# A change to a kernel

A Trainium2 kernel in Tile. Each change is traced through the code before it is run; then its result is given, and at the end why.

## The inputs

From the reference program:

~~~python
D_MODEL = 1024
BATCH = 1
SEQ = 1024
DEPTH = 1
D_INNER = 2 * D_MODEL
D_ATTN = D_INNER // 2
D_SSM = D_INNER - D_ATTN
SB_HEAD_DIM = 64
SB_HEADS = D_ATTN // SB_HEAD_DIM
SSM_HEAD_DIM = 64
SSM_HEADS = D_SSM // SSM_HEAD_DIM
SSM_GROUPS = 2
SSM_STATE = 128
CONV_WIDTH = 4
SSD_CHUNK = 128
Q_BLOCK = 128
NORM_EPS = 1e-6
D_XBC = D_SSM + 2 * SSM_GROUPS * SSM_STATE
D_PROJ = 4 * D_ATTN + D_XBC + SSM_HEADS + D_SSM
DT_MIN = 1e-3
DT_MAX = 1e-1
kernel_name = "hybrid_stickbreak_ssd_layer"
_drawn_inputs = setup_inputs
def setup_inputs(seed: int = 0) -> dict:
    key = jax.random.key(seed)
    ks = jax.random.split(key, 16)
    f = jnp.float32
    nrm = jax.random.normal
    x = nrm(ks[0], (BATCH, SEQ, D_MODEL), f)
    c = nrm(ks[1], (BATCH, D_MODEL), f)
    w_ada = nrm(ks[2], (DEPTH, D_MODEL, 3 * D_MODEL), f) * D_MODEL ** -0.5
    b_ada = 0.02 * nrm(ks[3], (DEPTH, 3 * D_MODEL), f)
    norm_in_gain = 1.0 + 0.1 * nrm(ks[4], (DEPTH, D_MODEL), f)
    w_in = nrm(ks[5], (DEPTH, D_MODEL, D_PROJ), f) * D_MODEL ** -0.5
    conv_w = nrm(ks[6], (DEPTH, CONV_WIDTH, D_XBC), f) * CONV_WIDTH ** -0.5
    conv_b = 0.02 * nrm(ks[7], (DEPTH, D_XBC), f)
    dt0 = jnp.exp(jax.random.uniform(ks[8], (DEPTH, SSM_HEADS), f, math.log(DT_MIN), math.log(DT_MAX)))
    dt_bias = dt0 + jnp.log(-jnp.expm1(-dt0))
    a_log = jnp.log(jax.random.uniform(ks[9], (DEPTH, SSM_HEADS), f, 1.0, 16.0))
    d_skip = 1.0 + 0.1 * nrm(ks[10], (DEPTH, SSM_HEADS), f)
    sb_norm_gain = 1.0 + 0.1 * nrm(ks[11], (DEPTH, D_ATTN), f)
    ssm_norm_gain = 1.0 + 0.1 * nrm(ks[12], (DEPTH, D_SSM), f)
    w_out = nrm(ks[13], (DEPTH, D_INNER, D_MODEL), f) * D_INNER ** -0.5
    norm_f_gain = 1.0 + 0.1 * nrm(ks[14], (D_MODEL,), f)
    return {"x": x, "c": c, "w_ada": w_ada, "b_ada": b_ada, "norm_in_gain": norm_in_gain,
            "w_in": w_in, "conv_w": conv_w, "conv_b": conv_b, "dt_bias": dt_bias,
            "a_log": a_log, "d_skip": d_skip, "sb_norm_gain": sb_norm_gain,
            "ssm_norm_gain": ssm_norm_gain, "w_out": w_out, "norm_f_gain": norm_f_gain}
def setup_inputs(seed=0):
    import zlib
    import numpy as np
    out = dict(_drawn_inputs(seed))
    spreads = {}
    factors = {'conv_b': 7.982, 'd_skip': 4.35}
    for name, (base, spread) in spreads.items():
        noise = np.random.default_rng([zlib.crc32(name.encode()), seed]).standard_normal(out[name].shape)
        drawn = base * np.exp(spread * noise) if base else spread * noise
        out[name] = jnp.asarray(drawn.astype(out[name].dtype))
    for name, factor in factors.items():
        out[name] = (out[name] * factor).astype(out[name].dtype)
    return out
~~~

## The kernel

This version passes the check below.

~~~python
from contextlib import ExitStack
import concourse.bass as bass
import concourse.tile as tile
from concourse import mybir
from concourse.masks import make_identity
from concourse._compat import with_exitstack
F32 = mybir.dt.float32
F32R = mybir.dt.float32r
AF = mybir.ActivationFunctionType
ALU = mybir.AluOpType
AX = mybir.AxisListType
P = 128
S = 1024
D = 1024
KT = 8
TB = 8
HALF = 512
DP = 6672
EPS = 1e-6
C_Q, C_K, C_V, C_Z, C_XBC, C_DT, C_ZS = 0, 1024, 2048, 3072, 4096, 5632, 5648
@with_exitstack
def hybrid_layer_kernel(
    ctx: ExitStack,
    tc: tile.TileContext,
    x: bass.AP,
    c: bass.AP,
    w_ada: bass.AP,
    b_ada: bass.AP,
    norm_in_gain: bass.AP,
    w_in: bass.AP,
    conv_w: bass.AP,
    conv_b: bass.AP,
    dt_bias: bass.AP,
    a_log: bass.AP,
    d_skip: bass.AP,
    sb_norm_gain: bass.AP,
    ssm_norm_gain: bass.AP,
    w_out: bass.AP,
    norm_f_gain: bass.AP,
    out: bass.AP,
):
    nc = tc.nc
    V, A, G, T, SP = nc.vector, nc.scalar, nc.gpsimd, nc.tensor, nc.sync
    cp = ctx.enter_context(tc.tile_pool(name="cp", bufs=1))
    hp = ctx.enter_context(tc.tile_pool(name="hp", bufs=1))
    wp = ctx.enter_context(tc.tile_pool(name="wp", bufs=2))
    sp = ctx.enter_context(tc.tile_pool(name="sp", bufs=2))
    dr = ctx.enter_context(tc.tile_pool(name="dr", bufs=1, space=bass.MemoryType.DRAM))
    pj = ctx.enter_context(tc.tile_pool(name="pj", bufs=3, space=bass.MemoryType.PSUM))
    pz = ctx.enter_context(tc.tile_pool(name="pz", bufs=2, space=bass.MemoryType.PSUM))
    pt = ctx.enter_context(tc.tile_pool(name="pt", bufs=2, space=bass.MemoryType.PSUM))
    pv = ctx.enter_context(tc.tile_pool(name="pv", bufs=1, space=bass.MemoryType.PSUM))
    uid = [0]
    def mk(pool, tag, shape, dtype=F32, bufs=None):
        uid[0] += 1
        kw = {} if bufs is None else {"bufs": bufs}
        return pool.tile(shape, dtype, tag=tag, name=f"{tag}_{uid[0]}", **kw)
    def const(name, shape, dtype=F32):
        return cp.tile(shape, dtype, tag=name, name=name)
    def big(dtype=F32):
        return mk(sp, "big", [P, S], dtype, bufs=8)
    def bank(pool, tag):
        return mk(pool, tag, [P, HALF])
    rows = mk(sp, "cbm", [P, 2, P], bufs=2)[:, 0, :]
    SP.dma_start(rows[0:8, :], c.rearrange("o (k p) -> (o k) p", p=P))
    SP.dma_start(rows[8:24, :], b_ada[:, 0:2048].rearrange("o (k p) -> (o k) p", p=P))
    SP.dma_start(rows[24:32, :], norm_in_gain.rearrange("o (k p) -> (o k) p", p=P))
    ident = const("ident", [P, P])
    make_identity(nc, ident)
    ones = const("ones", [P, P])
    G.memset(ones, 1.0)
    eps_t = const("eps_t", [P, 2])
    G.memset(eps_t[:, 0:1], EPS)
    G.memset(eps_t[:, 1:2], 4.0 * EPS)
    pr = bank(pv, "pv")
    T.transpose(pr[:, :32], rows[0:32, :], ident[0:32, 0:32])
    cols = const("cols", [P, P])
    V.tensor_copy(cols[:, 0:32], pr[:, :32])
    cact = const("cact", [P, 8])
    A.activation(cact, cols[:, 0:8], AF.Tanh, scale=0.5)
    V.scalar_tensor_tensor(cact, cact, 1.0, cols[:, 0:8], op0=ALU.add, op1=ALU.mult)
    V.tensor_scalar_mul(cact, cact, 0.5)
    def late_consts():
        tri = const("tri", [P, P])
        G.affine_select(out=tri, in_=ones, compare_op=ALU.is_ge, fill=0.0, base=0,
                        pattern=[[1, P]], channel_multiplier=-1)
        tmp4 = mk(sp, "st", [P, 4, P], bufs=2)
        trigt = tmp4[:, 0, :]
        G.affine_select(out=trigt, in_=ones, compare_op=ALU.is_gt, fill=0.0, base=0,
                        pattern=[[-1, P]], channel_multiplier=1)
        rowb = tmp4[:, 1, :]
        G.dma_start(rowb[0:48, :], conv_w.rearrange("o t (k p) -> (o t k) p", p=P))
        G.dma_start(rowb[48:60, :], conv_b.rearrange("o (k p) -> (o k) p", p=P))
        G.dma_start(rowb[60:68, :], sb_norm_gain.rearrange("o (k p) -> (o k) p", p=P))
        G.dma_start(rowb[68:76, :], ssm_norm_gain.rearrange("o (k p) -> (o k) p", p=P))
        dsk = const("dsk", [8, 2])
        G.dma_start(dsk, d_skip.rearrange("o (k e) -> (o k) e", e=2))
        dtb = const("dtb", [P, 16])
        G.dma_start(dtb, dt_bias.broadcast_to([P, 16]))
        alog = const("alog", [P, 16])
        G.dma_start(alog, a_log.broadcast_to([P, 16]))
        dsk_rows = tmp4[0:8, 2, :]
        V.tensor_copy(dsk_rows.rearrange("k (e r) -> k e r", e=2),
                      dsk.unsqueeze(2).broadcast_to([8, 2, 64]))
        pr = bank(pv, "pv")
        T.transpose(pr[:, :76], rowb[0:76, :], ident[0:76, 0:76])
        V.tensor_copy(cols[:, 32:108], pr[:, :76])
        pr = bank(pv, "pv")
        T.transpose(pr[:, :8], dsk_rows, ident[0:8, 0:8])
        dcol = const("dcol", [P, 8])
        V.tensor_copy(dcol, pr[:, :8])
        cw = const("cw", [P, 60])
        V.tensor_scalar_mul(cw, cols[:, 32:92], 0.5)
        aneg = const("aneg", [P, 16])
        A.activation(aneg, alog, AF.Exp)
        V.tensor_scalar_mul(aneg, aneg, -1.0)
        return tri, trigt, tmp4[:, 3, :], dtb, dcol, cw, aneg
    def run(gen):
        for _ in gen:
            pass
    def chain(*gens):
        for g_ in gens:
            yield from g_
    def weave(*parts, until_first=False):
        live = [[g_, tot, 0.0] for g_, tot in parts]
        head = live[0]
        while live if not until_first else head in live:
            it = min(live, key=lambda z: z[2] / z[1])
            try:
                it[2] += next(it[0])
            except StopIteration:
                live.remove(it)
    h_hi, h_lo = [None] * KT, [None] * KT
    def split_w(raw, hi_ap, lo_ap):
        A.copy(hi_ap, raw)
        G.tensor_tensor(lo_ap, raw, hi_ap.bitcast(F32), op=ALU.subtract)
    def wtile(dtype, tag):
        return mk(wp, tag, [P, S], dtype)
    last_w = [None]
    def load_f(col):
        raw = wtile(F32, "raw")
        last_w[0] = SP.dma_start(raw[:, :KT * P].rearrange("p (k f) -> p k f", f=P),
                                 w_in[0][:, col:col + P].rearrange("(k p) f -> p k f", p=P))
        return raw
    def split_f(raw):
        n = KT * P
        whi, wlo = wtile(F32R, "whi"), wtile(F32R, "wlo")
        split_w(raw[:, :n], whi[:, :n], wlo[:, :n])
        return whi, wlo
    def mm_f(ps, whi, wlo, k):
        ws = slice(k * P, (k + 1) * P)
        for n, (w, h) in enumerate(((whi, h_hi[k]), (whi, h_lo[k]), (wlo, h_hi[k]))):
            for b in range(2):
                T.matmul(ps[b], w[:, ws], h[:, b * HALF:(b + 1) * HALF],
                         start=(k == 0 and n == 0), stop=(k == KT - 1 and n == 2))
    def inproj_f(col, res):
        whi, wlo = split_f(load_f(col))
        ps = [bank(pj, "pj"), bank(pj, "pj")]
        for k in range(KT):
            mm_f(ps, whi, wlo, k)
            yield 1.3
        res.append(ps)
    def inproj_v(vc, with_dt, v_tiles, dt_raw):
        n = 272 if with_dt else 256
        wts = {}
        for k0, k1 in (((0, 3), (3, 6), (6, 8)) if with_dt else ((0, 4), (4, 8))):
            nk = k1 - k0
            if k0 < 6:
                raw, whi, wlo = wtile(F32, "raw"), wtile(F32R, "whi"), wtile(F32R, "wlo")
            else:
                raw, whi, wlo = big(), big(F32R), big(F32R)
            rv = raw[:, :nk * n].rearrange("p (k f) -> p k f", f=n)
            rs = slice(k0 * P, k1 * P)
            SP.dma_start(rv[:, :, :256], w_in[0][rs, C_V + vc * 256:C_V + (vc + 1) * 256]
                         .rearrange("(k p) f -> p k f", p=P))
            if with_dt:
                SP.dma_start(rv[:, :, 256:272], w_in[0][rs, C_DT:C_DT + 16]
                             .rearrange("(k p) f -> p k f", p=P))
            split_w(raw[:, :nk * n], whi[:, :nk * n], wlo[:, :nk * n])
            for k in range(k0, k1):
                wts[k] = (whi, wlo, slice((k - k0) * n, (k - k0 + 1) * n))
        for i in range(TB):
            ps = bank(pj, "pj")
            ts_ = slice(i * P, (i + 1) * P)
            for k in range(KT):
                whi, wlo, ws = wts[k]
                T.matmul(ps[:, :n], h_hi[k][:, ts_], whi[:, ws], start=(k == 0), stop=False)
                T.matmul(ps[:, :n], h_hi[k][:, ts_], wlo[:, ws], start=False, stop=False)
                T.matmul(ps[:, :n], h_lo[k][:, ts_], whi[:, ws], start=False, stop=(k == KT - 1))
            for j in range(2):
                A.copy(v_tiles[j][:, i * P:(i + 1) * P], ps[:, j * P:(j + 1) * P])
            if with_dt:
                V.tensor_tensor(dt_raw[:, i, :], ps[:, 256:272], dtb, op=ALU.add)
            yield 2.6
    def v_alloc():
        return [mk(sp, "v", [P, S], bufs=3) for _ in range(2)]
    xt = []
    ssq = const("ssq", [P, TB])
    rstd = const("rstd", [P, TB])
    for i in range(TB):
        t = big()
        SP.dma_start(t, x[0, i * P:(i + 1) * P, :])
        xt.append(t)
    def aw_tile(k, s):
        n = 2 * k + s
        if n < 8:
            tag = f"h{'hl'[s]}{7 - k}"
            return hp.tile([P, KT, P], F32, tag=tag, name=f"aw{n}")
        tag, bufs = (("bc", 4), ("v", 3), ("bc", 4), ("v", 3), ("bc", 4), ("v", 3), ("bc", 4), ("be", 3))[n - 8]
        return mk(sp, tag, [P, KT, P], bufs=bufs)
    aws = []
    first = []
    for k in range(KT):
        pair = []
        for s in range(2):
            aw = aw_tile(k, s)
            SP.dma_start(aw, w_ada[0][:, s * D + k * P:s * D + (k + 1) * P]
                         .rearrange("(k p) f -> p k f", p=P))
            pair.append(aw)
        aws.append(pair)
        if k < 2:
            first.append(load_f(C_XBC + (10 if k == 0 else 8) * P))
    for i in range(TB):
        junk = mk(sp, "om", [P, 1028], bufs=2)
        A.activation(junk[:, :S], xt[i], AF.Square, accum_out=ssq[:, i:i + 1])
        A.activation(rstd[:, i:i + 1], ssq[:, i:i + 1], AF.Sqrt, scale=1.0 / D, bias=eps_t[:, 0:1])
        V.reciprocal(rstd[:, i:i + 1], rstd[:, i:i + 1])
        V.tensor_scalar_mul(xt[i], xt[i], rstd[:, i:i + 1])
    shc = const("shc", [P, 8])
    gsc = const("gsc", [P, 8])
    for n in range(2):
        whi, wlo = mk(sp, "sq", [P, S], F32R, bufs=2), mk(sp, "be", [P, S], F32R, bufs=3)
        split_w(first[n], whi, wlo)
        first[n] = (whi, wlo)
    ps_c = [bank(pj, "pj"), bank(pj, "pj")]
    ps_b = [bank(pj, "pj"), bank(pz, "pz")]
    def modulate(k):
        pa = bank(pv, "pv")
        for kk in range(KT):
            T.matmul(pa[:, 1:2], aws[k][1][:, kk, :], cact[:, kk:kk + 1],
                     start=(kk == 0), stop=(kk == KT - 1))
        acc = mk(sp, "cd", [P, P], bufs=2)
        V.tensor_scalar_mul(acc, aws[k][0][:, 0, :], cact[:, 0:1])
        for kk in range(1, KT):
            V.scalar_tensor_tensor(acc, aws[k][0][:, kk, :], cact[:, kk:kk + 1], acc,
                                   op0=ALU.mult, op1=ALU.add)
        T.matmul(pa[:, 0:1], acc, ones[:, 0:1], start=True, stop=True)
        V.tensor_tensor(shc[:, k:k + 1], pa[:, 0:1], cols[:, 8 + k:9 + k], op=ALU.add)
        V.tensor_tensor(gsc[:, k:k + 1], pa[:, 1:2], cols[:, 16 + k:17 + k], op=ALU.add)
        V.tensor_scalar(gsc[:, k:k + 1], gsc[:, k:k + 1], 1.0, cols[:, 24 + k:25 + k],
                        op0=ALU.add, op1=ALU.mult)
        hh = hp.tile([P, S], F32R, tag=f"hh{k}", name=f"hh{k}")
        hl = hp.tile([P, S], F32R, tag=f"hl{k}", name=f"hl{k}")
        hf = mk(sp, "at", [P, S], bufs=2)
        for hb in range(2):
            ptt = bank(pt, "pt")
            for q in range(4):
                i = hb * 4 + q
                T.transpose(ptt[:, q * P:(q + 1) * P], xt[i][:, k * P:(k + 1) * P], ident)
            sl = slice(hb * HALF, (hb + 1) * HALF)
            A.activation(hf[:, sl], ptt, AF.Identity, scale=gsc[:, k:k + 1], bias=shc[:, k:k + 1])
        V.tensor_copy(hh, hf)
        V.tensor_tensor(hl[:, :HALF], hf[:, :HALF], hh[:, :HALF].bitcast(F32), op=ALU.subtract)
        G.tensor_tensor(hl[:, HALF:], hf[:, HALF:], hh[:, HALF:].bitcast(F32), op=ALU.subtract)
        h_hi[k], h_lo[k] = hh, hl
    modulate(0)
    for k in range(KT):
        if k + 1 < KT:
            modulate(k + 1)
        mm_f(ps_c, *first[0], k)
        mm_f(ps_b, *first[1], k)
    tri, trigt, acT, dtb, dcol, cw, aneg = late_consts()
    def conv_post(j, ps, dst):
        u = mk(sp, "om", [P, 1028], bufs=2)
        G.memset(u[:, 0:3], 0.0)
        for b in range(2):
            A.copy(u[:, 3 + b * HALF:3 + (b + 1) * HALF], ps[b])
        V.tensor_scalar(dst, u[:, 3:3 + S], cw[:, 36 + j:37 + j], cw[:, 48 + j:49 + j],
                        op0=ALU.mult, op1=ALU.add)
        for tap in range(2, -1, -1):
            V.scalar_tensor_tensor(dst, u[:, tap:tap + S], cw[:, 12 * tap + j:12 * tap + j + 1],
                                   dst, op0=ALU.mult, op1=ALU.add)
        th = mk(sp, "th", [P, S], bufs=1)
        A.activation(th, dst, AF.Tanh)
        V.scalar_tensor_tensor(dst, th, 1.0, dst, op0=ALU.add, op1=ALU.mult)
    def conv_tile(j, dst):
        res = []
        yield from inproj_f(C_XBC + j * P, res)
        conv_post(j, res[0], dst)
    u_d = dr.tile([KT, P, S], F32, tag="u_d", name="u_d")
    y_d = dr.tile([KT, P, S], F32, tag="y_d", name="y_d")
    sq_s = mk(sp, "sq", [P, S], bufs=2)
    xs = [None] * 8
    Cg, Bg = [None, None], [None, None]
    Cg[0] = mk(sp, "bc", [P, S], bufs=4)
    Bg[0] = mk(sp, "bc", [P, S], bufs=4)
    conv_post(10, ps_c, Cg[0])
    conv_post(8, ps_b, Bg[0])
    v_cur = v_alloc()
    tmp3 = mk(sp, "st", [P, 4, P], bufs=2)
    dt_raw = tmp3[:, 3, :].rearrange("p (i h) -> p i h", h=16)
    run(inproj_v(0, True, v_cur, dt_raw))
    def xs_tiles(js):
        for j in js:
            xs[j] = big()
            yield from conv_tile(j, xs[j])
    def bc_tiles(g):
        Cg[g] = mk(sp, "bc", [P, S], bufs=4)
        yield from conv_tile(10 + g, Cg[g])
        Bg[g] = mk(sp, "bc", [P, S], bufs=4)
        yield from conv_tile(8 + g, Bg[g])
    dt_f = dt_raw.rearrange("p i h -> p (i h)")
    ex = tmp3[:, 0, :]
    V.scalar_tensor_tensor(ex, dt_f, -1.0, dt_f, op0=ALU.mult, op1=ALU.min)
    A.activation(ex, ex, AF.Exp)
    den = tmp3[:, 1, :]
    V.tensor_scalar_add(den, ex, 2.0)
    V.reciprocal(den, den)
    V.tensor_tensor(ex, ex, den, op=ALU.mult)
    usq = den
    V.tensor_tensor(usq, ex, ex, op=ALU.mult)
    ser = tmp3[:, 2, :]
    NT = 10
    V.tensor_scalar(ser, usq, 1.0 / (2 * NT + 1), 1.0 / (2 * NT - 1), op0=ALU.mult, op1=ALU.add)
    for n in range(NT - 2, -1, -1):
        V.tensor_tensor(ser, ser, usq, op=ALU.mult)
        V.tensor_scalar_add(ser, ser, 1.0 / (2 * n + 1))
    V.tensor_tensor(ser, ser, ex, op=ALU.mult)
    dt_t = const("dt_t", [P, TB, 16])
    dt_tf = dt_t.rearrange("p i h -> p (i h)")
    V.tensor_scalar(dt_tf, dt_f, 0.0, None, op0=ALU.max)
    V.scalar_tensor_tensor(dt_tf, ser, 2.0, dt_tf, op0=ALU.mult, op1=ALU.add)
    ld = tmp3[:, 1, :].rearrange("p (i h) -> p i h", h=16)
    ldf = ld.rearrange("p i h -> p (i h)")
    V.tensor_tensor(ld, dt_t, aneg.unsqueeze(1).broadcast_to([P, TB, 16]), op=ALU.mult)
    pr = bank(pt, "pt")
    T.matmul(pr[:, 0:P], tri, ldf, start=True, stop=True)
    T.matmul(pr[:, P:2 * P], trigt, ldf, start=True, stop=True)
    T.matmul(pr[:, 2 * P:3 * P], ldf, tri, start=True, stop=True)
    acum = const("acum", [P, TB, 16])
    V.tensor_copy(acum.rearrange("p i h -> p (i h)"), pr[:, 0:P])
    dte = const("dte", [P, TB, 16])
    A.activation(dte.rearrange("p i h -> p (i h)"), pr[:, P:2 * P], AF.Exp)
    V.tensor_copy(acT, pr[:, 2 * P:3 * P])
    acT_d = dr.tile([P, P], F32, tag="acT_d", name="acT_d")
    A.dma_start(acT_d, acT)
    run(xs_tiles(range(0, 4)))
    def ssd_group(g):
        Ct, Bt = Cg[g], Bg[g]
        st = None
        hs = slice(8 * g, 8 * g + 8)
        for ch in range(TB):
            ts_ = slice(ch * P, (ch + 1) * P)
            abc = mk(sp, "be", [P, 8, P], bufs=3)
            r0 = ch * 16 + 8 * g
            A.dma_start(abc, acT_d[r0:r0 + 8, :].unsqueeze(0).broadcast_to([P, 8, P]))
            m = mk(sp, "at", [P, 8, P], bufs=2)
            for h in range(8):
                V.tensor_scalar(m[:, h, :], abc[:, h, :], acum[:, ch, 8 * g + h:8 * g + h + 1], 0.0,
                                op0=ALU.subtract, op1=ALU.min)
            A.activation(m, m, AF.Exp)
            A.activation(abc, abc, AF.Exp)
            cd = mk(sp, "cdy", [P, 8], bufs=2)
            V.tensor_copy(cd, abc[:, :, P - 1])
            pc = bank(pt, "pt")
            T.matmul(pc[:, 0:P], Bt[:, ts_], Ct[:, ts_], start=True, stop=True)
            T.transpose(pc[:, P:2 * P], Bt[:, ts_], ident)
            cbm = mk(sp, "cbm", [P, 2, P], bufs=2)
            V.tensor_tensor(cbm[:, 0, :], pc[:, 0:P], tri, op=ALU.mult)
            V.tensor_copy(cbm[:, 1, :], pc[:, P:2 * P])
            V.tensor_tensor(m, m, cbm[:, 0:1, :].broadcast_to([P, 8, P]), op=ALU.mult)
            px = bank(pt, "pt")
            for j in range(4):
                T.transpose(px[:, j * P:(j + 1) * P], xs[4 * g + j][:, ts_], ident)
            xd = mk(sp, "yo", [P, 2, 8, 64], bufs=2)
            V.tensor_tensor(xd[:, 0], px.rearrange("p (h r) -> p h r", r=64),
                            dt_t[:, ch, hs].unsqueeze(2).broadcast_to([P, 8, 64]), op=ALU.mult)
            py = bank(pz, "pz")
            if ch > 0:
                G.tensor_tensor(abc, abc, Ct[:, ts_].unsqueeze(1).broadcast_to([P, 8, P]), op=ALU.mult)
            for j in range(4):
                for e in range(2):
                    h = 2 * j + e
                    po = py[64 * e:64 * e + 64, j * P:(j + 1) * P]
                    T.matmul(po, xd[:, 0, h, :], m[:, h, :], start=True, stop=(ch == 0))
                if ch > 0:
                    for e in range(2):
                        h = 2 * j + e
                        po = py[64 * e:64 * e + 64, j * P:(j + 1) * P]
                        T.matmul(po, st[:, h, :], abc[:, h, :], start=False, stop=True)
            for j in range(4):
                jj = 4 * g + j
                V.scalar_tensor_tensor(xs[jj][:, ts_], xs[jj][:, ts_], dcol[:, jj:jj + 1],
                                       py[:, j * P:(j + 1) * P], op0=ALU.mult, op1=ALU.add)
            if ch < TB - 1:
                G.tensor_tensor(xd[:, 1], xd[:, 0],
                                dte[:, ch, hs].unsqueeze(2).broadcast_to([P, 8, 64]), op=ALU.mult)
                pst = bank(pv, "pv")
                T.matmul(pst, cbm[:, 1, :], xd[:, 1].rearrange("p h r -> p (h r)"), start=True, stop=True)
                nst = mk(sp, "st", [P, 8, 64], bufs=2)
                psv = pst.rearrange("p (h r) -> p h r", r=64)
                if ch == 0:
                    V.tensor_copy(nst, psv)
                else:
                    V.tensor_tensor(nst, st, cd.unsqueeze(2).broadcast_to([P, 8, 64]), op=ALU.mult)
                    V.tensor_tensor(nst, nst, psv, op=ALU.add)
                st = nst
            yield 3.4
    def gate_ssm(j):
        res = []
        yield from inproj_f(C_ZS + j * P, res)
        ps = res[0]
        th = mk(sp, "th", [P, S], bufs=1)
        for b in range(2):
            sl = slice(b * HALF, (b + 1) * HALF)
            A.activation(th[:, sl], ps[b], AF.Tanh, scale=0.5)
            V.scalar_tensor_tensor(th[:, sl], th[:, sl], 1.0, ps[b], op0=ALU.add, op1=ALU.mult)
        V.tensor_tensor(xs[j], xs[j], th, op=ALU.mult)
        SP.dma_start(u_d[j], xs[j])
        if j == 0:
            A.activation(sq_s, xs[j], AF.Square)
        else:
            sq = mk(sp, "om", [P, 1028], bufs=2)
            A.activation(sq[:, :S], xs[j], AF.Square)
            G.tensor_tensor(sq_s, sq_s, sq[:, :S], op=ALU.add)
    def row_rstd(sq, eps_i, name):
        pr_ = bank(pt, "pt")
        for i in range(TB):
            T.matmul(pr_[:, i:i + 1], sq[:, i * P:(i + 1) * P], ones[:, 0:1], start=True, stop=True)
        r = const(name, [P, TB])
        A.activation(r, pr_[:, 0:TB], AF.Sqrt, scale=1.0 / D, bias=eps_t[:, eps_i:eps_i + 1])
        V.reciprocal(r, r)
        return r
    sq_a_box = []
    def chunks(w):
        if w <= 512:
            return [(0, max(w, 256))]
        if w == 640:
            return [(0, 384), (384, 256)]
        return [(0, 512), (512, w - 512)] if w != 768 else [(0, 512), (512, 256)]
    def qk(p, box):
        qs, k1 = [None, None], [None, None]
        res = []
        yield from inproj_f(C_Q + p * P, res)
        ps = res.pop()
        for e in range(2):
            qs[e] = big(F32R)
        for b in range(2):
            sl = slice(b * HALF, (b + 1) * HALF)
            for e in range(2):
                lo, hi = 64 * e, 64 * e + 64
                ol, oh = 64 * (1 - e), 64 * (1 - e) + 64
                A.copy(qs[e][lo:hi, sl], ps[b][lo:hi, :])
                V.tensor_tensor(qs[e][ol:oh, sl], ps[b][lo:hi, :], qs[e][lo:hi, sl].bitcast(F32),
                                op=ALU.subtract)
        yield from inproj_f(C_K + p * P, res)
        ps = res.pop()
        k2 = mk(sp, "bc", [P, S], F32R, bufs=4)
        for e in range(2):
            k1[e] = big(F32R)
        for b in range(2):
            sl = slice(b * HALF, (b + 1) * HALF)
            for e in range(2):
                lo, hi = 64 * e, 64 * e + 64
                ol, oh = 64 * (1 - e), 64 * (1 - e) + 64
                A.copy(k1[e][lo:hi, sl], ps[b][lo:hi, :])
                V.tensor_copy(k1[e][ol:oh, sl], ps[b][lo:hi, :])
                V.tensor_tensor(k2[lo:hi, sl], ps[b][lo:hi, :], k1[e][lo:hi, sl].bitcast(F32),
                                op=ALU.subtract)
        box[p] = (qs, k1, k2)
    zgs = {}
    def zgate(p):
        res = []
        yield from inproj_f(C_Z + p * P, res)
        ps = res.pop()
        zg = mk(sp, "bc", [P, S], bufs=4)
        for b in range(2):
            sl = slice(b * HALF, (b + 1) * HALF)
            A.activation(zg[:, sl], ps[b], AF.Tanh, scale=0.5)
            V.scalar_tensor_tensor(zg[:, sl], zg[:, sl], 1.0, ps[b], op0=ALU.add, op1=ALU.mult)
        V.tensor_scalar(zg, zg, cols[:, 92 + p:93 + p], 0.5, op0=ALU.mult, op1=ALU.mult)
        zgs[p] = zg
    def attn_block(pav, qs, k1, k2, v_t, i, q):
        W = (i + 1) * P
        ats = []
        for e in range(2):
            lo, hi = 64 * e, 64 * e + 64
            be = mk(sp, "be", [P, S], bufs=3)
            om = mk(sp, "om", [P, 1028], bufs=2)
            G.memset(om[:, W:W + 1], 1.0)
            for (c0, cw_) in chunks(W):
                pzt = bank(pz, "pz")
                T.matmul(pzt[:, :cw_], qs[e][:, i * P:(i + 1) * P], k1[e][:, c0:c0 + cw_],
                         start=True, stop=False)
                T.matmul(pzt[:, :cw_], qs[e][lo:hi, i * P:(i + 1) * P], k2[lo:hi, c0:c0 + cw_],
                         start=False, stop=True)
                use = min(cw_, W - c0)
                A.activation(be[:, c0:c0 + use], pzt[:, :use], AF.Sigmoid, scale=0.125)
                A.activation(om[:, c0:c0 + use], pzt[:, :use], AF.Sigmoid, scale=-0.125)
            G.affine_select(out=be[:, W - P:W], in_=be[:, W - P:W], compare_op=ALU.is_gt,
                            fill=0.0, base=0, pattern=[[-1, P]], channel_multiplier=1)
            G.affine_select(out=om[:, W - P:W], in_=om[:, W - P:W], compare_op=ALU.is_gt,
                            fill=1.0, base=0, pattern=[[-1, P]], channel_multiplier=1)
            omr = om[:, 0:W][:, ::-1]
            V.tensor_tensor_scan(omr, omr, omr, 1.0, op0=ALU.mult, op1=ALU.bypass)
            V.tensor_tensor(be[:, :W], be[:, :W], om[:, 1:W + 1], op=ALU.mult)
            at = mk(sp, "at", [P, S], bufs=2)
            for j0 in range(0, i + 1, 4):
                j1 = min(i + 1, j0 + 4)
                ptt = bank(pt, "pt")
                for j in range(j0, j1):
                    T.transpose(ptt[:, (j - j0) * P:(j - j0 + 1) * P], be[:, j * P:(j + 1) * P], ident)
                if e == 0:
                    A.copy(at[:, j0 * P:j1 * P], ptt[:, :(j1 - j0) * P])
                else:
                    V.tensor_copy(at[:, j0 * P:j1 * P], ptt[:, :(j1 - j0) * P])
            ats.append(at)
            yield 0.35 * (i + 1)
        for j in range(i + 1):
            for e in range(2):
                T.matmul(pav[64 * e:64 * e + 64, q * P:(q + 1) * P],
                         v_t[:, j * P + 64 * e:j * P + 64 * e + 64],
                         ats[e][:, j * P:(j + 1) * P], start=(j == 0), stop=(j == i))
        yield 0.001
    def attn(p, box, v_t, late=False):
        qs, k1, k2 = box.pop(p)
        yo = mk(sp, "yo", [P, S], bufs=2)
        if p == 0:
            sq_a_box.append(mk(sp, "sq", [P, S], bufs=2))
        sq_a = sq_a_box[0]
        for hb in (1, 0):
            pav = bank(pv, "pv")
            for q in (3, 2, 1, 0):
                yield from attn_block(pav, qs, k1, k2, v_t, 4 * hb + q, q)
            sl = slice(hb * HALF, (hb + 1) * HALF)
            if p == 0:
                A.activation(sq_a[:, sl], pav, AF.Square)
            else:
                sq = mk(sp, "th", [P, S], bufs=1)
                A.activation(sq[:, sl], pav, AF.Square)
                G.tensor_tensor(sq_a[:, sl], sq_a[:, sl], sq[:, sl], op=ALU.add)
            if late:
                A.copy(yo[:, sl], pav)
            else:
                V.tensor_tensor(yo[:, sl], pav, zgs[p][:, sl], op=ALU.mult)
        if late:
            yos[p] = yo
        else:
            SP.dma_start(y_d[p], yo)
    yos = {}
    def gate_late(p):
        yield from zgate(p)
        V.tensor_tensor(yos[p], yos[p], zgs[p], op=ALU.mult)
        SP.dma_start(y_d[p], yos[p])
    row = {}
    def gate_row():
        gate_b = mk(sp, "sq", [P, S], bufs=2)
        for k in range(KT):
            gw = wtile(F32, "raw")
            SP.dma_start(gw[:, :D], w_ada[0][k * P:(k + 1) * P, 2048:3072])
            if k == 0:
                V.tensor_scalar_mul(gate_b, gw[:, :D], cact[:, 0:1])
            else:
                V.scalar_tensor_tensor(gate_b, gw[:, :D], cact[:, k:k + 1], gate_b,
                                       op0=ALU.mult, op1=ALU.add)
            yield 0.3
        gw = wtile(F32, "raw")
        SP.dma_start(gw[0:1, :D], b_ada[:, 2048:3072])
        V.tensor_tensor(gate_b[0:1, :], gate_b[0:1, :], gw[0:1, :D], op=ALU.add)
        for b in range(2):
            sl = slice(b * HALF, (b + 1) * HALF)
            pg = bank(pj, "pj")
            T.matmul(pg, ones, gate_b[:, sl], start=True, stop=True)
            V.tensor_copy(gate_b[:, sl], pg)
        yield 1.7
        row["gate"] = gate_b
    def load_wout(base, hi_t, lo_t, tags=("raw",)):
        for k in range(KT):
            raw = wtile(F32, tags[k % len(tags)])
            SP.dma_start(raw[:, :D], w_out[0][base + k * P:base + (k + 1) * P, :])
            A.copy(hi_t[k], raw[:, :D])
            (G if k % 2 else V).tensor_tensor(lo_t[k], raw[:, :D], hi_t[k].bitcast(F32), op=ALU.subtract)
    def load_y(src, i, gain):
        yr = mk(sp, "bc", [P, KT, P], bufs=4)
        V.tensor_copy(yr[:, 0, 0:1], mark)
        SP.dma_start(yr, src[:, :, i * P:(i + 1) * P].rearrange("k p t -> p k t"))
        if gain is not None:
            G.tensor_tensor(yr, yr, cols[:, gain:gain + 8].unsqueeze(2).broadcast_to([P, KT, P]), op=ALU.mult)
        yh = wtile(F32R, "whi")[:, :S]
        yl = wtile(F32R, "wlo")[:, :S]
        yf = yr.rearrange("p k t -> p (k t)")
        A.copy(yh, yf)
        V.tensor_tensor(yl, yf, yh.bitcast(F32), op=ALU.subtract)
        return yh, yl
    def outproj(yh, yl, w_h, w_l, res):
        ps = [bank(pj, "pj"), bank(pj, "pj")]
        for k in range(KT):
            ks = slice(k * P, (k + 1) * P)
            for n, (y, w) in enumerate(((yh, w_h[k]), (yh, w_l[k]), (yl, w_h[k]))):
                for b in range(2):
                    T.matmul(ps[b], y[:, ks], w[:, b * HALF:(b + 1) * HALF],
                             start=(k == 0 and n == 0), stop=(k == KT - 1 and n == 2))
            yield 1.3
        res.append(ps)
    t2_d = dr.tile([TB, P, D], F32, tag="t2_d", name="t2_d")
    mark = const("mark", [P, 1])
    def out_ssm():
        V.tensor_copy(mark, zgs[7][:, 0:1])
        wo_h = [hp.tile([P, S], F32R, tag=f"hh{k}", name=f"woh{k}") for k in range(KT)]
        wo_l = [hp.tile([P, S], F32R, tag=f"hl{k}", name=f"wol{k}") for k in range(KT)]
        with tc.issue_after(last_w[0].ins):
            load_wout(1024, wo_h, wo_l, ("raw", "whi", "wlo"))
        for i in range(TB):
            with tc.issue_after(last_w[0].ins):
                yh, yl = load_y(u_d, i, 100)
            res = []
            yield from outproj(yh, yl, wo_h, wo_l, res)
            ps = res[0]
            t2 = mk(sp, "bc", [P, S], bufs=4)
            V.tensor_copy(t2[:, 0:1], mark)
            with tc.issue_after(last_w[0].ins):
                SP.dma_start(t2, x[0, i * P:(i + 1) * P, :])
            t3 = mk(sp, "th", [P, S], bufs=1)
            for b in range(2):
                sl = slice(b * HALF, (b + 1) * HALF)
                V.scalar_tensor_tensor(t3[:, sl], ps[b], r_s[:, i:i + 1], row["gate"][:, sl],
                                       op0=ALU.mult, op1=ALU.mult)
            G.tensor_tensor(t2, t2, t3, op=ALU.add)
            SP.dma_start(t2_d[i], t2)
    weave((ssd_group(0), 27.0), (chain(bc_tiles(1), xs_tiles(range(4, 8))), 62.0))
    box = {}
    weave((ssd_group(1), 27.0), (chain(*[gate_ssm(j) for j in range(4)], qk(0, box)), 63.0))
    weave((attn(0, box, v_cur[0]), 25.0),
          (chain(zgate(0), *[gate_ssm(j) for j in range(4, 8)], qk(1, box)), 73.0))
    r_s = row_rstd(sq_s, 1, "r_s")
    for p in range(1, 7):
        v_here = v_cur[p % 2]
        parts, tot = ([zgate(p)], 31.0) if p < 6 else ([], 21.0)
        if p % 2 == 1:
            v_cur = v_alloc()
            parts.append(inproj_v((p + 1) // 2, False, v_cur, None))
            tot += 21.0
        if p == 2:
            parts.append(gate_row())
            tot += 4.0
        parts.append(qk(p + 1, box))
        weave((attn(p, box, v_here, p == 6), 25.0), (chain(*parts), tot))
    tail = chain(gate_late(6), zgate(7), out_ssm())
    weave((attn(7, box, v_cur[1]), 55.0), (tail, 104.0), until_first=True)
    r_a = row_rstd(sq_a_box[0], 0, "r_a")
    gf_b = mk(sp, "v", [P, S], bufs=3)
    SP.dma_start(gf_b, norm_f_gain.unsqueeze(0).broadcast_to([P, D]))
    slots = [("big", 8)] * 8 + [("v", 3)] * 2 + [("be", 3)] * 3 + [("at", 2)] * 2 + [("sq", 2)]
    wa = [mk(sp, t_, [P, S], F32R, bufs=n_) for t_, n_ in slots]
    for w_ in wa[10:]:
        V.tensor_copy(w_[:, 0:2], r_a[:, 0:2])
    wa_h, wa_l = wa[0::2], wa[1::2]
    with tc.issue_after(last_w[0].ins):
        load_wout(0, wa_h, wa_l)
    run(tail)
    fs = const("fs", [P, TB])
    for i in range(TB):
        yh, yl = load_y(y_d, i, None)
        res = []
        run(outproj(yh, yl, wa_h, wa_l, res))
        ps = res[0]
        t2 = mk(sp, "om", [P, 1028], bufs=2)[:, :S]
        V.tensor_copy(t2[:, 0:1], r_a[:, i:i + 1])
        SP.dma_start(t2, t2_d[i])
        r = mk(sp, "yo", [P, S], bufs=2)
        for b in range(2):
            sl = slice(b * HALF, (b + 1) * HALF)
            V.scalar_tensor_tensor(r[:, sl], ps[b], r_a[:, i:i + 1], row["gate"][:, sl],
                                   op0=ALU.mult, op1=ALU.mult)
        V.tensor_tensor(r, r, t2, op=ALU.add)
        sq = mk(sp, "th", [P, S], bufs=1)
        A.activation(sq, r, AF.Square, accum_out=fs[:, i:i + 1])
        A.activation(fs[:, i:i + 1], fs[:, i:i + 1], AF.Sqrt, scale=1.0 / D, bias=eps_t[:, 0:1])
        V.reciprocal(fs[:, i:i + 1], fs[:, i:i + 1])
        V.scalar_tensor_tensor(r, r, fs[:, i:i + 1], gf_b, op0=ALU.mult, op1=ALU.mult)
        SP.dma_start(out[0, i * P:(i + 1) * P, :], r)
_INS = ["x", "c", "w_ada", "b_ada", "norm_in_gain", "w_in", "conv_w", "conv_b", "dt_bias", "a_log",
        "d_skip", "sb_norm_gain", "ssm_norm_gain", "w_out", "norm_f_gain"]
_OUTS = [((1, S, D), "float32")]
def kernel(**inputs):
    import numpy as _np
    import concourse.bacc as _bacc
    import concourse.tile as _tile
    from concourse import mybir as _mybir
    from concourse.bass_utils import run_bass_kernel_spmd as _run
    nc = _bacc.Bacc("TRN2", target_bir_lowering=False, num_devices=1)
    arrays, args = {}, []
    for name in _INS:
        a = _np.ascontiguousarray(inputs[name])
        arrays[f"in_{name}_dram"] = a
        args.append(nc.dram_tensor(f"in_{name}_dram", a.shape, _mybir.dt.from_np(a.dtype), kind="ExternalInput").ap())
    for i, (shape, dtype) in enumerate(_OUTS):
        dt = _mybir.dt.from_np(_np.dtype(dtype))
        args.append(nc.dram_tensor(f"out_{i}_dram", shape, dt, kind="ExternalOutput").ap())
    with _tile.TileContext(nc, schedule_with_timeline_sim=True) as tc:
        hybrid_layer_kernel(tc, *args)
    r = _run(nc, [arrays], core_ids=[0])
    got = tuple(r.results[0][f"out_{i}_dram"] for i in range(len(_OUTS)))
    return got[0]
~~~

## The check

Each version is built for the chip and then run in the instruction-level simulator with its race detector on. The run must end, and the outputs must be finite and agree with the reference within bounds. A version can fail by a data race, a semaphore race, a deadlock, NaN or inf, wrong values, a read of memory that it has not written, or a refusal by the build. The simulator fills memory that was never written with NaN and refuses most reads of bytes that still belong to an earlier tile. Tile gives a tile its slot at its first write; tiles of one tag take their slots in the order in which the code first writes them, while other ready work may be reordered; a deadlock over slots is found when the kernel is built. The race detector takes semaphore waits and drains, with what follows from them, as order. Queue order serves between TensorE's matmuls and transposes, except in the row-tile case below; on another engine it does not order a compute instruction's write after an earlier compute instruction's read, whatever the distance. It also counts as data races, when nothing orders them, two engines on one PSUM bank and 32-partition quadrant, reads included; two matmuls from different row tiles of one tiling mode into one bank and quadrant; and two Pool instructions in which different Q7 cores both read or both write the same 16 partitions, the cores being counted from each operand's start partition. A wait on an engine's compute instruction covers its earlier compute instructions. Most reads of SBUF or PSUM bytes last written under another tensor's name are refused, padding included.

## Change 1, to the kernel above

~~~diff
--- before.py
+++ after.py
@@ -581,7 +581,10 @@
             A.copy(hi_t[k], raw[:, :D])
             (G if k % 2 else V).tensor_tensor(lo_t[k], raw[:, :D], hi_t[k].bitcast(F32), op=ALU.subtract)
     def load_y(src, i, gain):
-        yr = mk(sp, "bc", [P, KT, P], bufs=4)
+        if gain is not None and i < 3:
+            yr = mk(sp, "big", [P, KT, P], bufs=8)
+        else:
+            yr = mk(sp, "bc", [P, KT, P], bufs=4)
         V.tensor_copy(yr[:, 0, 0:1], mark)
         SP.dma_start(yr, src[:, :, i * P:(i + 1) * P].rearrange("k p t -> p k t"))
         if gain is not None:
@@ -616,7 +619,7 @@
             res = []
             yield from outproj(yh, yl, wo_h, wo_l, res)
             ps = res[0]
-            t2 = mk(sp, "bc", [P, S], bufs=4)
+            t2 = big() if i < 3 else mk(sp, "bc", [P, S], bufs=4)
             V.tensor_copy(t2[:, 0:1], mark)
             with tc.issue_after(last_w[0].ins):
                 SP.dma_start(t2, x[0, i * P:(i + 1) * P, :])
@@ -652,7 +655,7 @@
     SP.dma_start(gf_b, norm_f_gain.unsqueeze(0).broadcast_to([P, D]))
     slots = [("big", 8)] * 8 + [("v", 3)] * 2 + [("be", 3)] * 3 + [("at", 2)] * 2 + [("sq", 2)]
     wa = [mk(sp, t_, [P, S], F32R, bufs=n_) for t_, n_ in slots]
-    for w_ in wa[10:]:
+    for w_ in wa:
         V.tensor_copy(w_[:, 0:2], r_a[:, 0:2])
     wa_h, wa_l = wa[0::2], wa[1::2]
     with tc.issue_after(last_w[0].ins):
~~~

### Trace

1. Hunks in order.
 - `load_y`: for `gain is not None and i < 3`, that is `out_ssm` trips 0 to 2, `yr` moves from tag "bc" (4 slots) to "big" (8 slots).
 - `out_ssm`: `t2` for i < 3 moves from "bc" to `big()`.
 - The gating loop now covers all of `wa`, so the eight "big" weight tiles are first written by `V.tensor_copy(w_[:, 0:2], r_a[:, 0:2])`.

 Shapes are unchanged: [128, 8, 128] or [128, 1024] fp32 is 4096 bytes per partition, the size of a "big" slot. No pool grows.

2. Who holds "big" when `out_ssm` starts? Each `qk` takes four tiles: `qs[0..1]` and `k1[0..1]`. While attn(7) runs, qk(7)'s four are live. qk(6)'s four are given back after attn(6). So four slots are available to the tail during attn(7).
 - Trip 0 takes `yr` and `t2`, and trip 1 takes the same.
 - `yr` is released once `yh` and `yl` are computed; `t2` is released after `SP.dma_start(t2_d[i], t2)`.

 The fifth request, `yr` of trip 2, can reuse the slot of trip 0's `yr`. The first hunk closes on those releases.

3. Operands of the gating writes: `w_[:, 0:2]` is F32R in SBUF and `r_a[:, 0:2]` is fp32 in SBUF, both from partition 0, on VectorE. `row_rstd` writes `r_a` before them. `wa[10:]` takes the same form on identical shapes. `load_wout` then has `A.copy(hi_t[k], ...)` or the subtract into `lo_t[k]` overwrite all 1024 columns, so the two seeded columns do not survive. Legal.

4. Where does the code stand in the tail when `wa` is created? The weave is `weave((attn(7, ...), 55.0), (tail, 104.0), until_first=True)`, which stops when attn ends. The rest follows in `run(tail)`, after `load_wout(0, wa_h, wa_l)`. The split has to be computed.
 - attn(7) yields `0.35 * (i + 1)` twice and 0.001 once per block, i = 0..7: 0.7 × 36 + 0.008 = 25.208. Its final ratio is 25.208 / 55 = 0.4583.
 - Every tail yield is 1.3. The tail is chosen while its ratio is below attn's. After 36 yields it is 46.8 / 104 = 0.4500, so it runs again. After 37 it is 48.1 / 104 = 0.4625, so attn is chosen and raises StopIteration.
 - gate_late(6) uses 8 yields and zgate(7) uses 8. The other 21 belong to `out_ssm`: trip 0 has 8, trip 1 has 8, trip 2 has 5.

 The tail therefore pauses inside `outproj` of trip 2, after k = 4.

5. Which trip-2 tiles exist at the pause? `load_y(u_d, 2, 100)` comes before `yield from outproj`, so `yr` of trip 2 is written before the pause. `t2 = big() if i < 3 else ...` comes after outproj, so trip 2's `t2` is neither created nor written. It is traced only in `run(tail)`.

6. Order on "big" is then: `yr0, t2_0, yr1, t2_1, yr2`, the eight `wa[0..7]`, then `t2_2`. Tiles of one tag are first written in code order, so the eight gating writes precede `V.tensor_copy(t2[:, 0:1], mark)` of trip 2. The earlier five tiles and qk(7)'s four all release without `t2_2`, so `wa[0..7]` fill all eight slots. `t2_2` needs one of them back.

7. When is a "big" `wa` tile released? After the last reader: `wa[0..7]` are the hi and lo weights of k = 0..3, read by `run(outproj(yh, yl, wa_h, wa_l, res))` in every final trip. Can those matmuls go ahead without `t2_2`?
 - Trip 2's `t3` is in "th", with one slot, and is read by `G.tensor_tensor(t2, t2, t3, op=ALU.add)`, which waits on `t2_2`.
 - Trip 3's `t3` needs that "th" slot, so trip 3's two "pj" banks are never drained by its `scalar_tensor_tensor`.
 - "pj" has three banks. Trip 4 needs two, and the final loop's banks come after the tail's in first-write order.

 Final matmuls thus wait on the tail, the tail on `t2_2`, `t2_2` on `wa`, and `wa` on the final matmuls. The cycle is closed.

8. Could reordering let `t2_2` go first? Ready work may be reordered, but first writes within one tag may not. The weave's split is Python arithmetic, with 47.67 well between 46.8 and 48.1, so it is the same at every build. In the unmodified text `t2` is a "bc" tile and never queues behind `wa`.

9. Trips 3 to 7 use "bc", now with fewer claimants; no new fault is seen there. `gain=None` in the final loop keeps "bc".

10. Weighing: the third "big" `t2` falls after the eight weight tiles that take every slot of its tag, and those tiles cannot be freed before it. This is certain on any schedule and is met while slots are assigned, before any value is computed. The forecast is a deadlock over slots, found at build.

Verdict before the run: it deadlocks (chance of passing: 4 in 100).

### Result

The version deadlocked.

~~~text
DeadlockException: Deadlock detected!
Tile big_1488_9573 (needed by I-9574, InstTensorCopy from kernel.py::623) is waiting for a slot of tag 'big' of pool 'sp' (bufs=8); all of that tag's slots are held by big_1464_9491, big_1465_9492, big_1466_9493, big_1467_9494, big_1468_9495, big_1469_9496, big_1470_9497, big_1471_9498.
Tile om_1546_10109 (needed by I-10110, InstTensorCopy from kernel.py::671) is waiting for a slot of tag 'om' of pool 'sp' (bufs=2); all of that tag's slots are held by om_1530_9969, om_1538_10039.
Tile pj_1501_9656 (needed by I-9658, InstMatmult from kernel.py::604) is waiting for a slot of tag 'pj' of pool 'pj' (bufs=3); all of that tag's slots are held by pj_1493_9589, pj_1494_9590, pj_1500_9655.
Tile th_1496_9642 (needed by I-9643, InstTensorScalarPtr from kernel.py::629) is waiting for a slot of tag 'th' of pool 'sp' (bufs=1); all of that tag's slots are held by th_1489_9576.
Tile bc_1516_9837 (needed by I-9838, InstTensorCopy from kernel.py::623) is waiting for a slot of tag 'bc' of pool 'sp' (bufs=4); all of that tag's slots are held by bc_1495_9639, bc_1502_9705, bc_1509_9771, bc_1511_9779.
Tile whi_1512_9783 (needed by I-9785, InstTensorCopy from kernel.py::595) is waiting for a slot of tag 'whi' of pool 'wp' (bufs=2); all of that tag's slots are held by whi_1498_9651, whi_1505_9717.
If the tiles on a line above must be live at the same time, raise bufs= for their tag or give some of them another tag.
  line 703, in kernel: with _tile.TileContext(nc, schedule_with_timeline_sim=True) as tc:
~~~

## Trying a fix

Steps 5 to 7 found this: `big_1488_9573` at line 623 is trip 2's `t2`, and `big_1464_9491` to `big_1471_9498` are `wa[0..7]`. The `om`, `pj`, `th`, `bc` and `whi` lines follow. Trip 2's `t2` must leave "big"; the other moved tiles precede `wa`.

~~~diff
--- before.py
+++ after.py
@@ -620,5 +620,5 @@
             yield from outproj(yh, yl, wo_h, wo_l, res)
             ps = res[0]
-            t2 = big() if i < 3 else mk(sp, "bc", [P, S], bufs=4)
+            t2 = big() if i < 2 else mk(sp, "bc", [P, S], bufs=4)
             V.tensor_copy(t2[:, 0:1], mark)
             with tc.issue_after(last_w[0].ins):
~~~

Only `yr` of trips 0 to 2 and `t2` of trips 0 and 1 use "big" in the tail, all first written before `wa`. During attn(7), four free slots serve the first four; `yr` of trip 2 reuses trip 0's. Trip 2's `t2` heads the tail's "bc" sequence, where four slots cover `zgs[7]`, `t2` and the following `yr`. The remaining risk is the new gate on eight weight tiles, which waits only for `r_a` and earlier "big" releases. Chance of passing: 91 in 100.

The patched version passed the check.

The run confirms that moving one tile is enough: the patch cures the fault. It gives up trip 2's `t2` on "big"; five of the six moved tiles stay. First writing it before `outproj` is another place, not run. "heads the tail's "bc" sequence" is false: `zgs[6]` and `zgs[7]` come first in the tail, so it heads only `out_ssm`'s. The new gate is on ten weight tiles, not eight: the two "v" tiles wait for earlier releases of their own tag. No hunk was tested alone, and the patched version was not run on a chip.

## Why change 1 failed

The deciding rule, stated with the check, is that tiles of one tag are first written in code order. Here `until_first=True` makes code order depend on where the tail pauses: whatever a paused trip has not yet written comes after `wa`. In the first kernel `t2` is a "bc" tile and no `wa` tile uses that tag, so the pause put no weight tile ahead of it in its tag.

On a chip. The build stops while the instructions are being ordered, so no program exists and nothing reaches a chip.

The trace in hindsight. Steps 4 to 7 decided it, and they hold. The recount agrees: 0.7 × 36 + 0.008 = 25.208, over 55 gives 0.4583; 36 yields give 0.4500 and 37 give 0.4625; 37 is 8 + 8 + 8 + 8 + 5, a pause after k = 4 of trip 2. Step 1 leaves out that the two "v" tiles `wa[8]` and `wa[9]` are newly gated as well; this did not affect the result, and the patched version passes with that gate in place. Step 9 named no second fault, and the patched version's pass showed none.

To carry over. When a tile inside a generator that is paused part-way moves to a tag that later code fills completely, compute where the pause falls. Then list that tag's first writes in code order, and ask whether the filling tiles can be freed without the generator's remaining work.
